# A change to a kernel

A Trainium2 kernel in Tile. Each change is traced through the code before it is run; then its result is given, and at the end why.

## The inputs

From the reference program:

~~~python
D_MODEL = 1024
BATCH = 1
SEQ = 256
DEPTH = 1
HEAD_DIM = 64
BRANCH_HEADS = 6
BRANCH_WIDTH = BRANCH_HEADS * HEAD_DIM
N_BRANCH = 5
MOBA_BLOCK = 256
MOBA_TOPK = 3
MOBA_QCHUNK = 64
DILATED_GROUPS = ((128, 1), (512, 4), (2048, 16))
N_DIL_GROUPS = 3
BAND = 128
FOX_BLOCK = 128
GDN_CHUNK = 64
CONV_K = 4
MEM_LEN = 256
MEM_HEADS = 4
MEM_HEAD_DIM = BRANCH_WIDTH // MEM_HEADS
A_QKV = 3 * BRANCH_WIDTH
B_QK = 2 * N_DIL_GROUPS * BRANCH_WIDTH
B_V = BRANCH_WIDTH
C_QKV = 3 * BRANCH_WIDTH
C_F = BRANCH_HEADS
D_QKV = 3 * BRANCH_WIDTH
D_BETA = BRANCH_HEADS
D_DECAY = BRANCH_HEADS
E_Q = BRANCH_WIDTH
Z_W = N_BRANCH * BRANCH_WIDTH
MERGE_W = N_BRANCH * D_MODEL
IN_SPLIT_SIZES = (A_QKV, B_QK, B_V, C_QKV, C_F, D_QKV, D_BETA, D_DECAY, E_Q, Z_W, MERGE_W)
D_IN = A_QKV + B_QK + B_V + C_QKV + C_F + D_QKV + D_BETA + D_DECAY + E_Q + Z_W + MERGE_W
DEEPNORM_ALPHA = (2 * DEPTH) ** 0.25
DEEPNORM_BETA = (8 * DEPTH) ** -0.25
NEG = -1e30
LN_EPS = 1e-5
RMS_EPS = 1e-6
def setup_inputs(seed: int = 0) -> dict:
    key = jax.random.key(seed)
    ks = jax.random.split(key, 16)
    nrm = jax.random.normal
    x = nrm(ks[0], (BATCH, SEQ, D_MODEL), jnp.float32)
    mem = nrm(ks[1], (BATCH, MEM_LEN, D_MODEL), jnp.float32)
    mem_ln_g = 1.0 + 0.02 * nrm(ks[2], (D_MODEL,), jnp.float32)
    mem_ln_b = 0.02 * nrm(ks[3], (D_MODEL,), jnp.float32)
    w_in = nrm(ks[4], (DEPTH, D_MODEL, D_IN), jnp.float32) * D_MODEL ** -0.5
    b_in = 0.02 * nrm(ks[5], (DEPTH, D_IN), jnp.float32)
    conv_w = nrm(ks[6], (DEPTH, CONV_K, D_QKV), jnp.float32) * CONV_K ** -0.5
    a_log = jnp.log(jax.random.uniform(ks[7], (DEPTH, BRANCH_HEADS), jnp.float32, 1.0, 16.0))
    dt = jnp.exp(jax.random.uniform(ks[8], (DEPTH, BRANCH_HEADS), jnp.float32, np.log(1e-3), np.log(1e-1)))
    dt_bias = dt + jnp.log(-jnp.expm1(-dt))
    gdn_norm_w = 1.0 + 0.02 * nrm(ks[9], (DEPTH, HEAD_DIM), jnp.float32)
    w_mem_kv = nrm(ks[10], (DEPTH, D_MODEL, 2 * BRANCH_WIDTH), jnp.float32) * D_MODEL ** -0.5
    w_branch = nrm(ks[11], (DEPTH, N_BRANCH, BRANCH_WIDTH, D_MODEL), jnp.float32) * (BRANCH_WIDTH ** -0.5 * DEEPNORM_BETA)
    w_out = nrm(ks[12], (DEPTH, D_MODEL, D_MODEL), jnp.float32) * (D_MODEL ** -0.5 * DEEPNORM_BETA)
    ln_g = 1.0 + 0.02 * nrm(ks[13], (DEPTH, D_MODEL), jnp.float32)
    ln_b = 0.02 * nrm(ks[14], (DEPTH, D_MODEL), jnp.float32)
    return {'x': x, 'mem': mem, 'mem_ln_g': mem_ln_g, 'mem_ln_b': mem_ln_b, 'w_in': w_in, 'b_in': b_in, 'conv_w': conv_w, 'a_log': a_log, 'dt_bias': dt_bias, 'gdn_norm_w': gdn_norm_w, 'w_mem_kv': w_mem_kv, 'w_branch': w_branch, 'w_out': w_out, 'ln_g': ln_g, 'ln_b': ln_b}
def setup_inputs(seed=0):
    import zlib
    import numpy as np
    out = dict(_drawn_inputs(seed))
    spreads = {}
    factors = {'mem': 5.7,
     'mem_ln_g': 8.0,
     'mem_ln_b': 24.464,
     'b_in': 8.0,
     'a_log': 2.93,
     'gdn_norm_w': 64.0,
     'w_mem_kv': 5.579,
     'ln_g': 7.523,
     'ln_b': 7.871}
    for name, (base, spread) in spreads.items():
        noise = np.random.default_rng([zlib.crc32(name.encode()), seed]).standard_normal(out[name].shape)
        drawn = base * np.exp(spread * noise) if base else spread * noise
        out[name] = jnp.asarray(drawn.astype(out[name].dtype))
    for name, factor in factors.items():
        out[name] = (out[name] * factor).astype(out[name].dtype)
    return out
~~~

## The kernel

This version passes the check below. Parts that the changes do not touch are left out, as marked.

~~~python
from contextlib import ExitStack
import numpy as np
import concourse.bass as bass
import concourse.tile as tile
from concourse import mybir
from concourse._compat import with_exitstack
F32 = mybir.dt.float32
F32R = mybir.dt.float32r
AF = mybir.ActivationFunctionType
ALU = mybir.AluOpType
AX = mybir.AxisListType
P = 128
S = 256
D = 1024
KD = 8
BW = 384
H = 6
HD = 64
NB = 5
BIG = 1.0e30
ALPHA = 2.0 ** 0.25
LN_EPS = 1e-5
RMS_EPS = 1e-6
MAGIC = 1.5 * 2.0 ** 17
QSCALE = {"cq": -0.125, "aq": -0.125, "bq0": -0.125, "bq1": -0.125, "bq2": -0.125, "eq": 96.0 ** -0.5}
ORDER = ("dk dq cq dv ck zc av za ak zd aq bq0 bk0 bk2 bq1 merge_a bk1 bv"
         " merge_c zb bq2 ze eq mk mv merge_b merge_d merge_e").split()
MERGES = [n for n in ORDER if n.startswith("merge")]
STREAMS = "base c levels solve b a gate_d cross norm".split()
LIVES = 3, 3, 2, 3
SIDE, GAP, LD, SA, NRAW, NHI = 3, 1, 4, 1, 7, 3
CW, WARM, NPR, FINE, LATE = 6, 7, 7, 1, 4
FM = (["dq", "dk", "dv", "zc", "cq", "ck", "za", "aq", "ak", "zb"]
      + ["bq0", "bk0", "bq1", "bk1", "bq2", "bk2", "ze", "eq", "mk", "zd"])
TM = ["av", "bv", "mv"]
BR = {"a": 0, "b": 1, "c": 2, "d": 3, "e": 4}
C_ID, C_TRI, C_ONE, C_LO, C_MA, C_MG1, C_MG2, C_MG3 = (
    0, 128, 256, 384, 385, 769, 1153, 1537)
C_N = 1921
def _consts():
# ... lines 41 to 45 left out
    def mask(ok):
        m = np.where(ok, 0.0, BIG)
        return np.concatenate([m[:P, :P], m[P:, :]], axis=1)
    t = np.arange(S)
    d = t[:, None] - t[None, :]
# ... lines 51 to 57 left out
def kernel_body(ctx: ExitStack, tc: tile.TileContext, T: dict, out: bass.AP):
    nc = tc.nc
    cpool = ctx.enter_context(tc.tile_pool(name="cpool", bufs=1))
    wpool = ctx.enter_context(tc.tile_pool(name="wpool", bufs=3))
    f3 = ctx.enter_context(tc.tile_pool(name="f3", bufs=16))
    big = ctx.enter_context(tc.tile_pool(name="big", bufs=2))
    sp = ctx.enter_context(tc.tile_pool(name="sp", bufs=4))
    ps = ctx.enter_context(tc.tile_pool(name="ps", bufs=2, space=bass.MemoryType.PSUM))
    dr = ctx.enter_context(tc.tile_pool(name="dr", bufs=1, space=bass.MemoryType.DRAM))
    V_, A_, PE, G_ = nc.vector, nc.scalar, nc.tensor, nc.gpsimd
    uid = [0]
    def nm(s):
        uid[0] += 1
        return f"{s}_{uid[0]}"
    def bigt(shape, dt=F32):
        return big.tile(shape, dt, tag="big", name=nm("big"))
    def f3t(dt=F32, shape=(P, 3, S)):
        return f3.tile(list(shape), dt, tag="f3", name=nm("f3"))
    def spt(tag, shape, dt=F32, bufs=None):
        return sp.tile(list(shape), dt, tag=tag, name=nm(tag), bufs=bufs)
    def ct(name, shape, dt=F32):
        return cpool.tile(list(shape), dt, name=name)
    def pst(tag, shape, bufs):
        return ps.tile(list(shape), F32, tag=tag, name=nm(tag), bufs=bufs)
    def mmps(shape=(P, S)):
        return pst("mm", shape, 3)
    def lgps(shape):
        return pst("lg", shape, 2)
    def tpps(shape):
        return pst("tp", shape, 2)
    def avps(shape):
        return pst("av", shape, 1)
    def split(hi, lo, src):
        A_.activation(hi, src, AF.Copy)
        V_.tensor_tensor(lo, src, hi.bitcast(F32), op=ALU.subtract)
    def mm3(pt, lh, ll, rh, rl, first, last, keep=False):
        for l, r, start, stop in ((lh, rh, first, False), (lh, rl, False, False), (ll, rh, False, last)):
            ins = PE.matmul(pt, l, r, start=start, stop=stop)
            if keep:
                tc.keep_in_program_order(ins)
    xhi, xlo = ct("xhi", (P, KD, S), F32R), ct("xlo", (P, KD, S), F32R)
    cst = ct("cst", (P, C_N))
    vb, vcb = ct("vb", (P, 2, BW)), ct("vcb", (P, BW + 18))
    bcol = ct("bcol", (P, T["bcol"].shape[1]))
    cw, cwh = ct("cw", (P, 9, 4)), ct("cwh", (P, 9, 4))
    adt, gnw, mgb = ct("adt", (P, 12)), ct("gnw", (P, 1)), ct("mgb", (P, 2, KD))
    yacc = ct("yacc", (P, KD, S))
    sc, fg, ngt, beta = ct("sc", (P, 2, 18)), ct("fg", (P, 2, 18)), ct("ngt", (P, 2, 18)), ct("beta", (P, 2, 6))
    R = {}
    def K(o, n=P):
        return cst[:, o:o + n]
    ident = K(C_ID)
    def b_col(name, m):
        i = FM.index(name) * 3 + m
        return bcol[:, i:i + 1]
    units = []
    class Unit:
        def __init__(self, src, n, chunks, after=None, before=None, parts=1):
            self.src, self.n, self.chunks, self.after, self.before = src, n, chunks, after, before
            self.parts = [slice(i * n // parts, (i + 1) * n // parts) for i in range(parts)]
        def load(self):
            self.r = wpool.tile([P, 1024], F32, tag="raw", name=nm("raw"), bufs=NRAW)
# ... lines 120 to 123 left out
        def split(self):
            self.h = wpool.tile([P, 1024], F32R, tag="hi", name=nm("hi"), bufs=NHI)
            self.l = wpool.tile([P, 1024], F32R, tag="lo", name=nm("lo"), bufs=NHI)
            for i, p in enumerate(self.parts):
                if self.before is not None:
                    self.before[1](i, len(self.parts))
                split(self.h[:, p], self.l[:, p], self.r[:, p])
    def need(name):
        while name is not None and name not in done:
# ... lines 133 to 137 left out
        def chunk(u, k0, k1):
            if k0 == 0:
                need(a)
                st["p"] = mmps()
            ahi, alo = (xhi, xlo) if a is None else (R["mhi"], R["mlo"])
            h, l = (t[:, :u.n].rearrange("p (k c) -> p k c", k=KD) for t in (u.h, u.l))
            for k in range(k0, k1):
                mm3(st["p"], h[:, k], l[:, k], ahi[:, k], alo[:, k], k == 0, k == KD - 1)
# ... lines 146 to 151 left out
    def tm_block(w, n, evac, a=None, before=None):
        st = {}
        def chunk(u, i, kk):
            ahi, alo = (xhi, xlo) if a is None else (R["mhi"], R["mlo"])
            if i == 0 and kk == 0:
                st["p"] = [mmps((P, n)) for _ in range(2)]
            h, l = (t[:, :u.n].rearrange("p (k c) -> p k c", k=2) for t in (u.h, u.l))
            k = 2 * i + kk
            for t in range(2):
                ts = slice(t * P, (t + 1) * P)
                mm3(st["p"][t], ahi[:, k, ts], alo[:, k, ts], h[:, kk], l[:, kk], k == 0, k == KD - 1)
        def after():
            for t in range(2):
                evac(st["p"][t], t)
        for i in range(4):
            units.append(Unit(w[:, i * 2 * n:(i + 1) * 2 * n], 2 * n,
                              [lambda u, i=i: chunk(u, i, 0), lambda u, i=i: chunk(u, i, 1)],
                              after if i == 3 else None,
                              None if before is None else [lambda j, n, i=i, f=f: f(i, j, n) for f in before],
                              2 if before is not None and i < FINE else 1))
    done = set()
    held = [0]
    side = []
    def flag(name):
        done.add(name)
    tick, ready = [0], {}
    def stepper(gens, n, force=False):
        k = 0
        for g in list(gens):
            if k == n:
                break
            if not force and ready.get(id(g), 0) > tick[0]:
                continue
            try:
                d = next(g)
                if d is not False:
                    k += 1
                    ready[id(g)] = tick[0] + (GAP if d is None else d)
            except StopIteration:
                gens.remove(g)
    def wait(*names):
        while not all(n in done for n in names):
            yield False
    xraw = {}
    def load_x(i, j, n):
        if i % 2 == 0 and j == 0:
            xraw["t"] = wpool.tile([P, 4, S], F32, tag="raw", name=nm("raw"), bufs=NRAW)
# ... lines 199 to 216 left out
    def consts():
        for _ in range(CW):
            yield 1
        nc.sync.dma_start(vcb, T["vcb"].to_broadcast([P, BW + 18]))
        nc.sync.dma_start(bcol, T["bcol"])
        nc.sync.dma_start(cw, T["convw"])
        nc.sync.dma_start(adt, T["adt"].to_broadcast([P, 12]))
        nc.sync.dma_start(cst[:, :C_MA], T["cst"][:, :C_MA])
        flag("consts")
    zero = ct("zero", (P, 512), mybir.dt.bfloat16)
    V_.memset(zero, 0.0)
    wup = pst("lg", (P, 512), 2)
    for _ in range(WARM):
        PE.matmul(wup, zero[:, 0:P], zero, start=True, stop=True)
    def scalars():
        yield from wait("sc")
        nc.sync.dma_start(cst[:, C_MA:], T["cst"][:, C_MA:])
        nc.sync.dma_start(gnw, T["gnw"])
        nc.sync.dma_start(mgb, T["mgb"])
        nc.sync.dma_start(vb, T["vb"].to_broadcast([P, 2, BW]))
        V_.tensor_scalar(cwh, cw, 0.5, None, op0=ALU.mult)
        hb = bcol[:, 3 * len(FM):]
        V_.tensor_scalar(hb, hb, 0.5, None, op0=ALU.mult)
        for n, f in [("z" + i, 0.5) for i in BR] + list(QSCALE.items()):
            i = FM.index(n) * 3
            V_.tensor_scalar(bcol[:, i:i + 3], bcol[:, i:i + 3], f, None, op0=ALU.mult)
        flag("bias")
        yield
        a, lp = ct("a", (P, 2, 12)), ct("lp", (P, 2, 12))
        e, s1, s2, ea = ct("e", (P, 24)), ct("s1", (P, 24)), ct("s2", (P, 24)), ct("ea", (P, 6))
        for t in range(2):
            V_.tensor_scalar(a[:, t, 0:6], sc[:, t, 0:6], -1.0, None, op0=ALU.mult)
            V_.tensor_tensor(a[:, t, 6:12], sc[:, t, 6:12], adt[:, 6:12], op=ALU.add)
        af, lpf = a.rearrange("p t c -> p (t c)"), lp.rearrange("p t c -> p (t c)")
        V_.scalar_tensor_tensor(e, af, -1.0, af, op0=ALU.mult, op1=ALU.max)
        A_.activation(beta, sc[:, :, 12:18], AF.Exp, scale=-1.0)
        A_.activation(ea, adt[:, 0:6], AF.Exp)
        yield
        A_.activation(e, e, AF.Exp, scale=-1.0)
        V_.tensor_scalar(beta, beta, 1.0, None, op0=ALU.add)
        V_.reciprocal(beta, beta)
        V_.tensor_scalar(ea, ea, -1.0, None, op0=ALU.mult)
        yield
        V_.tensor_scalar(s1, e, 2.0, None, op0=ALU.add)
        V_.reciprocal(s1, s1)
        V_.tensor_tensor(s1, s1, e, op=ALU.mult)
        V_.tensor_tensor(s2, s1, s1, op=ALU.mult)
        V_.tensor_scalar(lpf, s2, 2.0 / 17, None, op0=ALU.mult)
        for n in (15, 13, 11, 9, 7, 5, 3):
            V_.scalar_tensor_tensor(lpf, lpf, 2.0 / n, s2, op0=ALU.add, op1=ALU.mult)
        V_.scalar_tensor_tensor(lpf, lpf, 2.0, s1, op0=ALU.add, op1=ALU.mult)
        V_.scalar_tensor_tensor(lpf, af, 0.0, lpf, op0=ALU.max, op1=ALU.add)
        yield
        for t in range(2):
            V_.tensor_scalar(fg[:, t, 0:6], lp[:, t, 0:6], -1.0, None, op0=ALU.mult)
            V_.tensor_tensor(lp[:, t, 6:12], lp[:, t, 6:12], ea, op=ALU.mult)
            V_.tensor_scalar(fg[:, t, 6:12], lp[:, t, 6:12], MAGIC, -MAGIC, op0=ALU.add, op1=ALU.add)
            V_.tensor_tensor(fg[:, t, 12:18], lp[:, t, 6:12], fg[:, t, 6:12], op=ALU.subtract)
        yield
        pt = tpps((P, 2, 18))
        PE.matmul(pt[:, 0], K(C_TRI), fg[:, 0], start=True, stop=True)
        PE.matmul(pt[:, 1], K(C_ONE), fg[:, 0], start=True, stop=False)
        PE.matmul(pt[:, 1], K(C_TRI), fg[:, 1], start=False, stop=True)
        p2 = tpps((18, S))
        PE.matmul(p2, fg[:, 0], K(C_TRI, 256), start=True, stop=False)
        PE.matmul(p2[:, P:], fg[:, 1], K(C_TRI), start=False, stop=True)
        yield
        V_.tensor_scalar(ngt, pt, -1.0, None, op0=ALU.mult)
        grow = ct("grow", (18, S))
        V_.tensor_copy(grow, p2)
        R["gscr"] = dr.tile([18, S], F32, name="gscr")
        yield
        nc.sync.dma_start(R["gscr"], grow)
        flag("scalars")
    dconv = {}
    def d_block(key, name):
        ci = FM.index(name) * 3
        def conv(xp, m):
            yield from wait("bias")
            w = cwh[:, ci + m]
            y = spt("yc", (P, S), bufs=2)
# ... lines 298 to 326 left out
    def d_front():
        ssd, sqd = ct("ssd", (P, 2, 2, 6)), ct("sqd", (P, 2, 2, 6))
        rq, cj = ct("rq", (P, 2, 6)), ct("cj", (P, 2, 6))
        R["rq"] = rq
        for qi, key in ((1, "k"), (0, "q")):
            yield from wait((key, 2))
            for t in range(2):
                pt = tpps((P, 3, P))
# ... lines 335 to 341 left out
        V_.tensor_scalar(ssd, ssd, RMS_EPS, None, op0=ALU.add)
        yield from wait("scalars", ("v", 2))
        A_.activation(sqd, ssd, AF.Sqrt)
        V_.reciprocal(cj, ssd[:, 1])
        V_.tensor_tensor(cj, cj, beta, op=ALU.mult)
        yield
        V_.reciprocal(rq, sqd[:, 0])
        V_.tensor_scalar(rq, rq, 0.125, None, op0=ALU.mult)
        W = R["V"] = f3t(shape=(P, 2, 6, HD))
        for t in range(2):
            pt = tpps((P, 6, HD))
            for m in range(3):
                PE.transpose(pt[:, 2 * m:2 * m + 2], dconv["v"][:, m, t * P:(t + 1) * P], ident)
            yield
            V_.tensor_tensor(W[:, t], pt, sqd[:, 1, t, :, None].to_broadcast([P, 6, HD]), op=ALU.mult)
        AT, PT = bigt([P, 18, P]), bigt([P, 18, P])
        R["AT"], R["PT"] = AT, PT
        Gs = {}
        def rows(h):
            Gs[h] = G = spt("gr", (P, 2, S), bufs=2)
            for x in range(2):
                r0 = 6 + 6 * x + h
                nc.sync.dma_start(G[:, x], R["gscr"][r0:r0 + 1].to_broadcast([P, S]))
        rows(0)
        rows(1)
        yield
        yield
        yield
        def head(h):
            m, r = h // 2, slice((h % 2) * 64, (h % 2) * 64 + 64)
            E = spt("pr", (P, 3, P), bufs=NPR)
            G = Gs.pop(h)
            V_.scalar_tensor_tensor(E[:, 0:2], G[:, 0], ngt[:, 0, 6 + h:7 + h], G[:, 1], op0=ALU.add, op1=ALU.add)
            V_.scalar_tensor_tensor(E[:, 2], G[:, 0, P:], ngt[:, 1, 6 + h:7 + h], G[:, 1, P:], op0=ALU.add, op1=ALU.add)
            G_.affine_select(E[:, 0::2], E[:, 0::2], pattern=[[0, 2], [1, P]], compare_op=ALU.is_ge,
                             fill=-BIG, base=0, channel_multiplier=-1)
            yield
            kT, qT = dconv["k"][r, m], dconv["q"][r, m]
            pts = []
            for rhs in (kT, qT):
                pt = lgps((P, 3, P))
                PE.matmul(pt[:, 0:2], kT[:, 0:P], rhs, start=True, stop=True)
                PE.matmul(pt[:, 2], kT[:, P:], rhs[:, P:], start=True, stop=True)
                pts.append(pt)
            yield
            A_.activation(E[:, 0:2], E[:, 0:2], AF.Exp, bias=ngt[:, 0, 12 + h:13 + h])
            A_.activation(E[:, 2], E[:, 2], AF.Exp, bias=ngt[:, 1, 12 + h:13 + h])
            if h + 2 < H:
                rows(h + 2)
            yield
            for pt, dst in zip(pts, (AT, PT)):
                V_.scalar_tensor_tensor(dst[:, h:h + 13:12], pt[:, 0:2], cj[:, 0, h:h + 1], E[:, 0:2], op0=ALU.mult, op1=ALU.mult)
                V_.scalar_tensor_tensor(dst[:, 6 + h], pt[:, 2], cj[:, 1, h:h + 1], E[:, 2], op0=ALU.mult, op1=ALU.mult)
                yield
        for h in range(H):
            yield from head(h)
        flag("AT")
    def d_base():
        yield from wait("AT")
        AT = R["AT"]
        ascr = dr.tile([8, 12, 16, 16], F32, name="ascr")
        t16, u16 = ct("t16", (96, 16, 16)), ct("u16", (96, 16, 16))
        a16, tmp = ct("a16", (96, 16, 16)), ct("tmp16", (96, 225))
        Tc, Uc = R["Tc"], R["Uc"] = spt("pr", (P, 12, 32), bufs=NPR), f3t(shape=(P, 12, 64))
        G_.memset(Tc, 0.0)
        G_.memset(Uc, 0.0)
        for b in range(8):
            r = slice(16 * b, 16 * b + 16)
            nc.sync.dma_start(ascr[b].rearrange("g j c -> j g c"), AT[r, 0:12, r])
            if b % 2:
                yield
        V_.memset(t16, 0.0)
        V_.memset(t16.rearrange("p i c -> p (i c)")[:, 0::17], 1.0)
        yield
        nc.sync.dma_start(a16, ascr.rearrange("b g j c -> (b g) j c"))
        for _ in range(4):
            yield
        for i in range(1, 16):
            pr = tmp[:, :i * i].rearrange("p (c j) -> p c j", c=i)
            V_.tensor_tensor(pr, t16[:, 0:i, 0:i].rearrange("p j c -> p c j"),
                             a16[:, 0:i, i][:, None, :].to_broadcast([96, i, i]), op=ALU.mult)
            V_.tensor_reduce(t16[:, i, 0:i], pr, axis=AX.X, op=ALU.add, negate=True)
            if i % 2 or i > 8:
                yield
        V_.tensor_copy(u16, t16.rearrange("p i c -> p c i"))
        yield
        scrs = []
        for src in (t16, u16):
            scr = dr.tile([8, 12, 16, 16], F32, name=nm("scr"))
            nc.sync.dma_start(scr.rearrange("b g j c -> (b g) j c"), src)
            scrs.append(scr)
        for _ in range(3):
            yield
        for b in range(8):
            r = slice(16 * b, 16 * b + 16)
            for scr, dst, n in zip(scrs, (Tc, Uc), (2, 4)):
                c = slice(16 * (b % n), 16 * (b % n) + 16)
                nc.sync.dma_start(dst[r, :, c], scr[b].rearrange("g j c -> j g c"))
            yield
        for _ in range(3):
            yield
        flag("base")
    def d_levels():
        yield from wait("base")
        AT, Tc, Uc = R["AT"], R["Tc"], R["Uc"]
        y = tpps((P, 12, 16))
# ... lines 448 to 488 left out
    def d_solve():
        yield from wait("levels")
        AT, PT, Uc, V = R["AT"], R["PT"], R["Uc"], R["V"]
        W = f3t(shape=(P, 2, 6, HD))
        def solve(g):
            hs, hsl = range(3 * g, 3 * g + 3), slice(3 * g, 3 * g + 3)
            for t in range(2):
# ... lines 496 to 502 left out
                for b in range(2):
                    r = slice(64 * b, 64 * b + 64)
                    if b == 1:
                        pt = tpps((P, 3, HD))
                        for x, h in enumerate(hs):
                            PE.matmul(pt[r, x], AT[0:64, 6 * t + h, r], W[0:64, t, h], start=True, stop=True)
                        yield
                        V_.tensor_tensor(V[r, t, hsl], V[r, t, hsl], pt[r], op=ALU.subtract)
                        yield
                    pt = tpps((P, 3, HD))
                    for x, h in enumerate(hs):
                        PE.matmul(pt[r, x], Uc[r, 6 * t + h], V[r, t, h], start=True, stop=True)
                    yield
                    V_.tensor_copy(W[r, t, hsl], pt[r])
                    yield
        live = [solve(0), solve(1)]
        while live:
            stepper(live, 2)
            yield 1
        od = R["od"] = f3t(shape=(P, 2, 6, HD))
        rq = R["rq"]
        for t in range(2):
            pt = lgps((P, 6, HD))
            for h in range(H):
                if t == 0:
                    PE.matmul(pt[:, h], PT[:, h], W[:, 0, h], start=True, stop=True)
                else:
                    PE.matmul(pt[:, h], PT[:, 12 + h], W[:, 0, h], start=True, stop=False)
                    PE.matmul(pt[:, h], PT[:, 6 + h], W[:, 1, h], start=False, stop=True)
                if h % 2:
                    yield
            V_.tensor_tensor(od[:, t], pt, rq[:, t, :, None].to_broadcast([P, 6, HD]), op=ALU.mult)
            yield
            sq = spt("pr", (P, 6, HD), bufs=NPR)
            A_.activation(sq, od[:, t], AF.Square)
            yield
            ss = spt("ss", (P, 6), bufs=2)
            V_.tensor_reduce(ss, sq, axis=AX.X, op=ALU.add)
            V_.tensor_scalar(ss, ss, 1.0 / HD, RMS_EPS, op0=ALU.mult, op1=ALU.add)
            yield
            A_.activation(ss, ss, AF.Sqrt)
            yield
            V_.reciprocal(ss, ss)
            V_.tensor_tensor(od[:, t], od[:, t], ss[:, :, None].to_broadcast([P, 6, HD]), op=ALU.mult)
        flag("od")
    def z_block(br):
        def evac(p, m, b):
            if m == 0:
# ... lines 551 to 559 left out
        fm_block("z" + br, evac)
    def gate(oT, zs, m, dst, scalar=None):
        g = spt("og", (P, S), bufs=2)
        if scalar is None:
            V_.tensor_tensor(g, oT, zs[:, m], op=ALU.mult)
        else:
            V_.scalar_tensor_tensor(g, oT, scalar, zs[:, m], op0=ALU.mult, op1=ALU.mult)
        yield
        split(dst[0][:, m], dst[1][:, m], g)
    def proj_qk(name, scale):
        def evac(p, m, b):
            if m == 0:
                R[name] = f3t()
            A_.activation(R[name][:, m], p, AF.Identity, bias=b, scale=1.0 if scale is None else scale)
            if m == 2:
                flag(name)
        fm_block(name, evac)
    def proj_v(name, i):
        def evac(p, t):
            if t == 0:
                R[name] = f3t(shape=(P, 2, BW))
            V_.tensor_tensor(R[name][:, t], p, vb[:, i], op=ALU.add)
            if t == 1:
                flag(name)
        tm_block(T["wt"][TM.index(name)], BW, evac)
    SL = ((0, slice(0, P)), (1, slice(P, 384)))
    def attend(br, groups, vname, maskf, width):
        yield from wait("z" + br, vname, *[n for g in groups for n in g])
        v, zs = R[vname], R["z" + br]
        dst = R["og" + br] = (f3t(F32R), f3t(F32R))
        avt = {}
        ng = len(groups)
        def head(h):
            m, r = h // 2, slice((h % 2) * 64, (h % 2) * 64 + 64)
            mx, sm_ = spt("mx", (P, 2, ng), bufs=4), spt("sm", (P, 2, ng), bufs=4)
            L = []
            for g, (qn, kn) in enumerate(groups):
                q, k = R[qn], R[kn]
                mk = yield from maskf(h, g)
                pt = lgps((P, 384))
                PE.matmul(pt[:, 0:P], q[r, m, 0:P], k[r, m, 0:P], start=True, stop=True)
                PE.matmul(pt[:, P:], q[r, m, P:], k[r, m], start=True, stop=True)
                yield
                l = spt("pr", (P, 384), bufs=NPR)
                for t, sl in SL:
                    V_.tensor_tensor_reduce(l[:, sl], pt[:, sl], mk[:, sl], 1.0, 3.0e38, ALU.add, ALU.min, mx[:, t, g:g + 1])
                L.append(l)
            if ng > 1:
                mm_ = spt("mm", (P, 2), bufs=4)
                V_.tensor_reduce(mm_, mx, axis=AX.X, op=ALU.min)
            else:
                mm_ = mx[:, :, 0]
            yield
            for g, l in enumerate(L):
                for t, sl in SL:
                    A_.activation(l[:, sl], l[:, sl], AF.Exp, bias=mm_[:, t:t + 1], scale=-1.0, accum_out=sm_[:, t, g:g + 1])
                yield
                if g:
                    V_.tensor_tensor(L[0], L[0], l, op=ALU.add)
            rs = spt("rs", (P, 2), bufs=4)
            if ng > 1:
                V_.tensor_reduce(rs, sm_, axis=AX.X, op=ALU.add)
                V_.reciprocal(rs, rs)
            else:
                V_.reciprocal(rs, sm_[:, :, 0])
            l = L[0]
            for t, sl in SL:
                V_.tensor_scalar(l[:, sl], l[:, sl], rs[:, t:t + 1], None, op0=ALU.mult)
            yield
            pt = tpps((P, 3, P))
            for x in range(3):
                PE.transpose(pt[:, x], l[:, x * P:(x + 1) * P], ident)
            yield
            pT = spt("pT", (P, 3, P), bufs=3)
            A_.activation(pT, pt, AF.Copy)
            yield
            if h % 2 == 0:
                avt[m] = avps((P, S))
            av = avt[m]
            vs = slice(h * HD, h * HD + HD)
            PE.matmul(av[r], v[:, 0, vs], pT[:, 0:2], start=True, stop=False)
            PE.matmul(av[r, P:], v[:, 1, vs], pT[:, 2], start=False, stop=True)
            if h % 2 == 1:
                yield
                yield from gate(av, zs, m, dst)
        todo = [head(h) for h in range(H)]
        live = []
        while todo or live:
            while todo and len(live) < width:
                live.append(todo.pop(0))
            stepper(live, width)
            yield 1
        flag("og" + br)
    def mask_c(h, g):
        mf = spt("mf", (P, 384), bufs=2)
        nc.sync.dma_start(mf[:, P:], R["gscr"][h:h + 1].to_broadcast([P, S]))
        yield
        yield
        yield
        V_.scalar_tensor_tensor(mf[:, 0:P], mf[:, P:2 * P], ngt[:, 0, h:h + 1], K(C_MA), op0=ALU.add, op1=ALU.add)
        V_.scalar_tensor_tensor(mf[:, P:], mf[:, P:], ngt[:, 1, h:h + 1], K(C_MA + P, S), op0=ALU.add, op1=ALU.add)
        return mf
    def mask_s(o):
        def f(h, g):
            return K(o[g], 384)
            yield
        return f
    st, mv, rstd = ct("st", (P, 2, 2, 6)), ct("mv", (P, 2, 2)), ct("rstd", (P, 2))
    def mem_norm():
        yield from wait("bk2", "od")
        held[0] = 2
        yield
# ... lines 672 to 674 left out
        mr = [wpool.tile([P, 1024], F32, tag="raw", name=nm("raw"), bufs=NRAW) for _ in range(2)]
        for t in range(2):
            nc.sync.dma_start(mr[t], T["mem"][t * P:(t + 1) * P])
        for _ in range(6):
            yield
# ... lines 680 to 701 left out
        held[0] = 0
# ... lines 703 to 712 left out
    def evac_ve(p, t):
        if t == 0:
            R["ve"] = f3t(shape=(P, 2, BW))
        A_.activation(R["ve"][:, t], p, AF.Copy)
        if t == 1:
            flag("ve")
    def token_gate(o, zs, br, scalar=None):
        dst = R["og" + br] = (f3t(F32R), f3t(F32R))
        for m in range(3):
            pt = tpps((P, S))
            for t in range(2):
                PE.transpose(pt[:, t * P:(t + 1) * P], o[:, t, m * P:(m + 1) * P], ident)
            yield
            yield from gate(pt, zs, m, dst, scalar)
        flag("og" + br)
    HQ = [[(0, 0, 96)], [(0, 96, 128), (1, 0, 64)], [(1, 64, 128), (2, 0, 32)], [(2, 0, 128)]]
    def cross():
        yield from wait("ze", "eq", "ve")
        ke, kp, qe, ve = R["ke"], R["kp"], R["eq"], R["ve"]
        oe = f3t(shape=(P, 2, BW))
        avt, smt = {}, {}
        def head(t, h):
            if h == 0:
                smt[t] = spt("sme", (P, 4), bufs=2)
            pt = lgps((P, S))
            parts = HQ[h]
            for i, (m, a0, a1) in enumerate(parts):
                krhs = kp if (h == 3) else ke[:, m]
                PE.matmul(pt, qe[a0:a1, m, t * P:(t + 1) * P], krhs[a0:a1], start=i == 0, stop=i == len(parts) - 1)
            yield
            mxe = spt("mxe", (P, 1), bufs=3)
            V_.tensor_reduce(mxe, pt, axis=AX.X, op=ALU.max, negate=True)
            yield
            pe = spt("pr", (P, S), bufs=NPR)
            A_.activation(pe, pt, AF.Exp, bias=mxe, accum_out=smt[t][:, h:h + 1])
            yield
            p2 = tpps((P, 2, P))
            for x in range(2):
                PE.transpose(p2[:, x], pe[:, x * P:(x + 1) * P], ident)
            yield
            pT = spt("pT", (P, 2, P), bufs=3)
            A_.activation(pT, p2, AF.Copy)
            yield
            if h == 0:
                avt[t] = avps((P, 4, 96))
            for x in range(2):
                PE.matmul(avt[t][:, h], pT[:, x], ve[:, x, h * 96:(h + 1) * 96], start=x == 0, stop=x == 1)
            if h == 3:
                yield
                rse = spt("rse", (P, 4), bufs=2)
                V_.reciprocal(rse, smt[t])
                V_.tensor_tensor(oe[:, t].rearrange("p (h d) -> p h d", h=4), avt[t],
                                 rse[:, :, None].to_broadcast([P, 4, 96]), op=ALU.mult)
        todo = [head(t, h) for t in range(2) for h in range(4)]
        live = []
        while todo or live:
            while todo and len(live) < LIVES[3]:
                live.append(todo.pop(0))
            stepper(live, LIVES[3])
            yield 1
        yield from token_gate(oe, R["ze"], "e")
    def d_gate():
        yield from wait("od", "zd")
        yield from token_gate(R["od"].rearrange("p t h d -> p t (h d)"), R["zd"], "d", gnw)
    yhl = []
    def merge_branch(br, first, last):
        n = BR[br]
        for d in range(KD):
            st_ = {}
# ... lines 782 to 788 left out
            def chunk(u, st_=st_):
                need("og" + br)
                gh, gl = R["og" + br]
                p = st_["p"] = mmps()
                h, l = (t[:, :u.n].rearrange("p (k c) -> p k c", k=3) for t in (u.h, u.l))
                for k in range(3):
                    mm3(p, h[:, k], l[:, k], gh[:, k], gl[:, k], k == 0, k == 2)
# ... lines 796 to 807 left out
    fin = {}
    late = []
    class Late(Unit):
        def split(self):
            self.h, self.l = [f3t(F32R, (P, 512)) for _ in range(2)], [f3t(F32R, (P, 512)) for _ in range(2)]
            for c in range(2):
                split(self.h[c], self.l[c], self.r[:, c * 512:(c + 1) * 512])
    def late_units():
        for k in (6, 7):
            units.append(Late(T["wo"][:, k * 1024:(k + 1) * 1024], 1024, []))
            late.append((units[-1], k))
    def out_units():
        PC = [((0, 512), (512, 1024)), ((0, 512), (512, 768), (768, 1024))]
        def out_mm(u, k, t, i, first, last):
            lo, hi = PC[t][i]
            ts = slice(t * P, (t + 1) * P)
            yh, yl = (y[:, k % 3, ts] for y in yhl[k // 3])
            if k > 5:
                h, l = (x[lo // 512][:, lo % 512:lo % 512 + hi - lo] for x in (u.h, u.l))
            else:
                h, l = u.h[:, lo:hi], u.l[:, lo:hi]
            mm3(fin["p"][t][i][:, :hi - lo], yh, yl, h, l, first, last, keep=not first)
        def chunk(u, k, t):
            if k == 0 and t == 0:
                fin["p"] = [[pst("lg", (P, 512), 2), pst("lg", (P, 512), 2)],
                            [pst("tp", (P, 512), 2), pst("tp", (P, 512), 2), mmps((P, 512))]]
                warm = spt("warm", (P, 1), bufs=1)
                A_.activation(warm, yhl[2][0][:, 1, 0:1].bitcast(F32), AF.Sqrt, scale=0.0, bias=0.0)
            if k < 3:
                for i in range(len(PC[t])):
                    out_mm(u, k, t, i, k == 0, False)
            elif t == 0:
                late.append((u, k))
        for k in range(6):
            units.append(Unit(T["wo"][:, k * 1024:(k + 1) * 1024], 1024,
                              [lambda u, k=k: chunk(u, k, 0), lambda u, k=k: chunk(u, k, 1)]))
        def finish():
            xres, lngb = R["xres"], R["lngb"]
            st2 = [ct(f"st{t}", (P, len(PC[t]), 6)) for t in range(2)]
            def norm(t):
                V_.bn_aggr(mv[:, t], st2[t].rearrange("p c s -> p (c s)"))
                rs = rstd[:, t:t + 1]
                V_.tensor_scalar(rs, mv[:, t, 1:2], LN_EPS, None, op0=ALU.add)
                A_.activation(rs, rs, AF.Sqrt)
# ... lines 852 to 866 left out
    def load_res():
        yield from wait("ogd", "ve")
        xres = R["xres"] = bigt([P, 2, D])
        nc.sync.dma_start(xres, T["x"].rearrange("(t p) d -> p t d", p=P))
        lngb = R["lngb"] = bigt([P, 2, D])
        nc.sync.dma_start(lngb, T["lngb"].to_broadcast([P, 2, D]))
        for _ in range(8):
# ... lines 874 to 940 left out
    def fm(m):
        n = m.shape[1] // P
        return m.reshape(KD, P, n, P).transpose(1, 2, 0, 3).reshape(P, n * 1024)
# ... lines 944 to 966 left out
def kernel(**inputs):
# ... lines 968 to 971 left out
    for name, a in _layout(inputs).items():
        arrays[f"in_{name}_dram"] = a
        T[name] = nc.dram_tensor(f"in_{name}_dram", a.shape, mybir.dt.from_np(a.dtype), kind="ExternalInput").ap()
    out = nc.dram_tensor("out_0_dram", (S, D), F32, kind="ExternalOutput").ap()
# ... lines 976 to 980 left out
~~~

## The check

Each version is built for the chip and then run in the instruction-level simulator with its race detector on. The run must end, and the outputs must be finite and agree with the reference within bounds. A version can fail by a data race, a semaphore race, a deadlock, NaN or inf, wrong values, a read of memory that it has not written, or a refusal by the build. The simulator fills memory that was never written with NaN and refuses most reads of bytes that still belong to an earlier tile. Tile gives a tile its slot at its first write; tiles of one tag take their slots in the order in which the code first writes them, while other ready work may be reordered; a deadlock over slots is found when the kernel is built. The race detector takes semaphore waits and drains, with what follows from them, as order. Queue order serves between TensorE's matmuls and transposes, except in the row-tile case below; on another engine it does not order a compute instruction's write after an earlier compute instruction's read, whatever the distance. It also counts as data races, when nothing orders them, two engines on one PSUM bank and 32-partition quadrant, reads included; two matmuls from different row tiles of one tiling mode into one bank and quadrant; and two Pool instructions in which different Q7 cores both read or both write the same 16 partitions, the cores being counted from each operand's start partition. A wait on an engine's compute instruction covers its earlier compute instructions. Most reads of SBUF or PSUM bytes last written under another tensor's name are refused, padding included.

## Change 1, to the kernel above

~~~diff
--- before.py
+++ after.py
@@ -27,7 +27,7 @@
          " merge_c zb bq2 ze eq mk mv merge_b merge_d merge_e").split()
 MERGES = [n for n in ORDER if n.startswith("merge")]
 STREAMS = "base c levels solve b a gate_d cross norm".split()
-LIVES = 3, 3, 2, 3
+LIVES = 2, 2, 1, 2
 SIDE, GAP, LD, SA, NRAW, NHI = 3, 1, 4, 1, 7, 3
 CW, WARM, NPR, FINE, LATE = 6, 7, 7, 1, 4
 FM = (["dq", "dk", "dv", "zc", "cq", "ck", "za", "aq", "ak", "zb"]
@@ -81,8 +81,8 @@
         return ps.tile(list(shape), F32, tag=tag, name=nm(tag), bufs=bufs)
     def mmps(shape=(P, S)):
         return pst("mm", shape, 3)
-    def lgps(shape):
-        return pst("lg", shape, 2)
+    def lgps():
+        return pst("lg", (P, 2, 512), 1)
     def tpps(shape):
         return pst("tp", shape, 2)
     def avps(shape):
@@ -95,6 +95,12 @@
             ins = PE.matmul(pt, l, r, start=start, stop=stop)
             if keep:
                 tc.keep_in_program_order(ins)
+    def together(*products):
+        for i, (pt, l, r, start, stop) in enumerate(products):
+            ins = PE.matmul(pt, l, r, start=start, stop=stop)
+            if i:
+                tc.keep_in_program_order(ins)
+    HR = (slice(0, 64), slice(64, 128))
     xhi, xlo = ct("xhi", (P, KD, S), F32R), ct("xlo", (P, KD, S), F32R)
     cst = ct("cst", (P, C_N))
     vb, vcb = ct("vb", (P, 2, BW)), ct("vcb", (P, BW + 18))
@@ -225,9 +231,9 @@
         flag("consts")
     zero = ct("zero", (P, 512), mybir.dt.bfloat16)
     V_.memset(zero, 0.0)
-    wup = pst("lg", (P, 512), 2)
+    wup = lgps()
     for _ in range(WARM):
-        PE.matmul(wup, zero[:, 0:P], zero, start=True, stop=True)
+        PE.matmul(wup[:, 0], zero[:, 0:P], zero, start=True, stop=True)
     def scalars():
         yield from wait("sc")
         nc.sync.dma_start(cst[:, C_MA:], T["cst"][:, C_MA:])
@@ -357,44 +363,52 @@
         AT, PT = bigt([P, 18, P]), bigt([P, 18, P])
         R["AT"], R["PT"] = AT, PT
         Gs = {}
-        def rows(h):
-            Gs[h] = G = spt("gr", (P, 2, S), bufs=2)
-            for x in range(2):
-                r0 = 6 + 6 * x + h
-                nc.sync.dma_start(G[:, x], R["gscr"][r0:r0 + 1].to_broadcast([P, S]))
+        def rows(m):
+            for h in (2 * m, 2 * m + 1):
+                Gs[h] = G = spt("gr", (P, 2, S), bufs=2)
+                for x in range(2):
+                    r0 = 6 + 6 * x + h
+                    nc.sync.dma_start(G[:, x], R["gscr"][r0:r0 + 1].to_broadcast([P, S]))
         rows(0)
-        rows(1)
-        yield
-        yield
-        yield
-        def head(h):
-            m, r = h // 2, slice((h % 2) * 64, (h % 2) * 64 + 64)
-            E = spt("pr", (P, 3, P), bufs=NPR)
-            G = Gs.pop(h)
-            V_.scalar_tensor_tensor(E[:, 0:2], G[:, 0], ngt[:, 0, 6 + h:7 + h], G[:, 1], op0=ALU.add, op1=ALU.add)
-            V_.scalar_tensor_tensor(E[:, 2], G[:, 0, P:], ngt[:, 1, 6 + h:7 + h], G[:, 1, P:], op0=ALU.add, op1=ALU.add)
-            G_.affine_select(E[:, 0::2], E[:, 0::2], pattern=[[0, 2], [1, P]], compare_op=ALU.is_ge,
-                             fill=-BIG, base=0, channel_multiplier=-1)
-            yield
-            kT, qT = dconv["k"][r, m], dconv["q"][r, m]
-            pts = []
-            for rhs in (kT, qT):
-                pt = lgps((P, 3, P))
-                PE.matmul(pt[:, 0:2], kT[:, 0:P], rhs, start=True, stop=True)
-                PE.matmul(pt[:, 2], kT[:, P:], rhs[:, P:], start=True, stop=True)
-                pts.append(pt)
-            yield
-            A_.activation(E[:, 0:2], E[:, 0:2], AF.Exp, bias=ngt[:, 0, 12 + h:13 + h])
-            A_.activation(E[:, 2], E[:, 2], AF.Exp, bias=ngt[:, 1, 12 + h:13 + h])
-            if h + 2 < H:
-                rows(h + 2)
-            yield
-            for pt, dst in zip(pts, (AT, PT)):
-                V_.scalar_tensor_tensor(dst[:, h:h + 13:12], pt[:, 0:2], cj[:, 0, h:h + 1], E[:, 0:2], op0=ALU.mult, op1=ALU.mult)
-                V_.scalar_tensor_tensor(dst[:, 6 + h], pt[:, 2], cj[:, 1, h:h + 1], E[:, 2], op0=ALU.mult, op1=ALU.mult)
+        yield
+        yield
+        yield
+        def pair(m):
+            hs = (2 * m, 2 * m + 1)
+            Es = []
+            for h in hs:
+                E = spt("pr", (P, 3, P), bufs=NPR)
+                G = Gs.pop(h)
+                V_.scalar_tensor_tensor(E[:, 0:2], G[:, 0], ngt[:, 0, 6 + h:7 + h], G[:, 1], op0=ALU.add, op1=ALU.add)
+                V_.scalar_tensor_tensor(E[:, 2], G[:, 0, P:], ngt[:, 1, 6 + h:7 + h], G[:, 1, P:], op0=ALU.add, op1=ALU.add)
+                G_.affine_select(E[:, 0::2], E[:, 0::2], pattern=[[0, 2], [1, P]], compare_op=ALU.is_ge,
+                                 fill=-BIG, base=0, channel_multiplier=-1)
+                Es.append(E)
                 yield
-        for h in range(H):
-            yield from head(h)
+            if m < 2:
+                rows(m + 1)
+            k, q = dconv["k"][:, m], dconv["q"][:, m]
+            lg = lgps()[:, :, :384].rearrange("p x (b c) -> p x b c", b=3)
+            pts = [[lg[:, x] for x in range(2)], [tpps((P, 3, P)) for _ in hs]]
+            mms = []
+            for rhs, pt in zip((k, q), pts):
+                mms += [(pt[x][:, 0:2], k[HR[x], 0:P], rhs[HR[x]], True, True) for x in range(2)]
+                mms += [(pt[x][:, 2], k[HR[x], P:], rhs[HR[x], P:], True, True) for x in range(2)]
+            together(*mms)
+            yield
+            for x, h in enumerate(hs):
+                E = Es[x]
+                A_.activation(E[:, 0:2], E[:, 0:2], AF.Exp, bias=ngt[:, 0, 12 + h:13 + h])
+                A_.activation(E[:, 2], E[:, 2], AF.Exp, bias=ngt[:, 1, 12 + h:13 + h])
+            yield
+            for i, dst in enumerate((AT, PT)):
+                for x, h in enumerate(hs):
+                    pt, E = pts[i][x], Es[x]
+                    V_.scalar_tensor_tensor(dst[:, h:h + 13:12], pt[:, 0:2], cj[:, 0, h:h + 1], E[:, 0:2], op0=ALU.mult, op1=ALU.mult)
+                    V_.scalar_tensor_tensor(dst[:, 6 + h], pt[:, 2], cj[:, 1, h:h + 1], E[:, 2], op0=ALU.mult, op1=ALU.mult)
+                    yield
+        for m in range(3):
+            yield from pair(m)
         flag("AT")
     def d_base():
         yield from wait("AT")
@@ -521,8 +535,9 @@
             yield 1
         od = R["od"] = f3t(shape=(P, 2, 6, HD))
         rq = R["rq"]
+        lg = lgps()[:, :, :384].rearrange("p t (h d) -> p t h d", h=6)
         for t in range(2):
-            pt = lgps((P, 6, HD))
+            pt = lg[:, t]
             for h in range(H):
                 if t == 0:
                     PE.matmul(pt[:, h], PT[:, h], W[:, 0, h], start=True, stop=True)
@@ -584,65 +599,73 @@
         tm_block(T["wt"][TM.index(name)], BW, evac)
     SL = ((0, slice(0, P)), (1, slice(P, 384)))
     def attend(br, groups, vname, maskf, width):
-        yield from wait("z" + br, vname, *[n for g in groups for n in g])
+        yield from wait("z" + br, vname)
         v, zs = R[vname], R["z" + br]
         dst = R["og" + br] = (f3t(F32R), f3t(F32R))
-        avt = {}
         ng = len(groups)
-        def head(h):
-            m, r = h // 2, slice((h % 2) * 64, (h % 2) * 64 + 64)
-            mx, sm_ = spt("mx", (P, 2, ng), bufs=4), spt("sm", (P, 2, ng), bufs=4)
-            L = []
+        def pair(m):
+            mx, sm_ = [[spt(n, (P, 2, ng), bufs=6) for _ in range(2)] for n in ("mx", "sm")]
+            L = [[], []]
             for g, (qn, kn) in enumerate(groups):
-                q, k = R[qn], R[kn]
-                mk = yield from maskf(h, g)
-                pt = lgps((P, 384))
-                PE.matmul(pt[:, 0:P], q[r, m, 0:P], k[r, m, 0:P], start=True, stop=True)
-                PE.matmul(pt[:, P:], q[r, m, P:], k[r, m], start=True, stop=True)
+                yield from wait(qn, kn)
+                q, k = R[qn][:, m], R[kn][:, m]
+                mk = yield from maskf(m, g)
+                lg = lgps()
+                pts = [lg[:, x, :384] for x in range(2)]
+                together(*[(pts[x][:, 0:P], q[HR[x], 0:P], k[HR[x], 0:P], True, True) for x in range(2)],
+                         *[(pts[x][:, P:], q[HR[x], P:], k[HR[x]], True, True) for x in range(2)])
                 yield
-                l = spt("pr", (P, 384), bufs=NPR)
+                for x in range(2):
+                    l = spt("pr", (P, 384), bufs=NPR)
+                    for t, sl in SL:
+                        V_.tensor_tensor_reduce(l[:, sl], pts[x][:, sl], mk[x][:, sl], 1.0, 3.0e38, ALU.add, ALU.min, mx[x][:, t, g:g + 1])
+                    L[x].append(l)
+                    if x == 0:
+                        yield
+            mms = []
+            for x in range(2):
+                if ng > 1:
+                    mm_ = spt("mm", (P, 2), bufs=4)
+                    V_.tensor_reduce(mm_, mx[x], axis=AX.X, op=ALU.min)
+                else:
+                    mm_ = mx[x][:, :, 0]
+                mms.append(mm_)
+            yield
+            for g in range(ng):
+                for x in range(2):
+                    l = L[x][g]
+                    for t, sl in SL:
+                        A_.activation(l[:, sl], l[:, sl], AF.Exp, bias=mms[x][:, t:t + 1], scale=-1.0, accum_out=sm_[x][:, t, g:g + 1])
+                    yield
+                    if g:
+                        V_.tensor_tensor(L[x][0], L[x][0], l, op=ALU.add)
+            for x in range(2):
+                rs = spt("rs", (P, 2), bufs=4)
+                if ng > 1:
+                    V_.tensor_reduce(rs, sm_[x], axis=AX.X, op=ALU.add)
+                    V_.reciprocal(rs, rs)
+                else:
+                    V_.reciprocal(rs, sm_[x][:, :, 0])
+                l = L[x][0]
                 for t, sl in SL:
-                    V_.tensor_tensor_reduce(l[:, sl], pt[:, sl], mk[:, sl], 1.0, 3.0e38, ALU.add, ALU.min, mx[:, t, g:g + 1])
-                L.append(l)
-            if ng > 1:
-                mm_ = spt("mm", (P, 2), bufs=4)
-                V_.tensor_reduce(mm_, mx, axis=AX.X, op=ALU.min)
-            else:
-                mm_ = mx[:, :, 0]
-            yield
-            for g, l in enumerate(L):
-                for t, sl in SL:
-                    A_.activation(l[:, sl], l[:, sl], AF.Exp, bias=mm_[:, t:t + 1], scale=-1.0, accum_out=sm_[:, t, g:g + 1])
-                yield
-                if g:
-                    V_.tensor_tensor(L[0], L[0], l, op=ALU.add)
-            rs = spt("rs", (P, 2), bufs=4)
-            if ng > 1:
-                V_.tensor_reduce(rs, sm_, axis=AX.X, op=ALU.add)
-                V_.reciprocal(rs, rs)
-            else:
-                V_.reciprocal(rs, sm_[:, :, 0])
-            l = L[0]
-            for t, sl in SL:
-                V_.tensor_scalar(l[:, sl], l[:, sl], rs[:, t:t + 1], None, op0=ALU.mult)
-            yield
-            pt = tpps((P, 3, P))
-            for x in range(3):
-                PE.transpose(pt[:, x], l[:, x * P:(x + 1) * P], ident)
-            yield
-            pT = spt("pT", (P, 3, P), bufs=3)
-            A_.activation(pT, pt, AF.Copy)
-            yield
-            if h % 2 == 0:
-                avt[m] = avps((P, S))
-            av = avt[m]
-            vs = slice(h * HD, h * HD + HD)
-            PE.matmul(av[r], v[:, 0, vs], pT[:, 0:2], start=True, stop=False)
-            PE.matmul(av[r, P:], v[:, 1, vs], pT[:, 2], start=False, stop=True)
-            if h % 2 == 1:
-                yield
-                yield from gate(av, zs, m, dst)
-        todo = [head(h) for h in range(H)]
+                    V_.tensor_scalar(l[:, sl], l[:, sl], rs[:, t:t + 1], None, op0=ALU.mult)
+            yield
+            pts = [tpps((P, 3, P)) for _ in range(2)]
+            for pt, l in zip(pts, L):
+                for x in range(3):
+                    PE.transpose(pt[:, x], l[0][:, x * P:(x + 1) * P], ident)
+            yield
+            pT = [spt("pT", (P, 3, P), bufs=4) for _ in range(2)]
+            for x in range(2):
+                A_.activation(pT[x], pts[x], AF.Copy)
+            yield
+            av = avps((P, S))
+            vs = [slice((2 * m + x) * HD, (2 * m + x + 1) * HD) for x in range(2)]
+            together(*[(av[HR[x]], v[:, 0, vs[x]], pT[x][:, 0:2], True, False) for x in range(2)],
+                     *[(av[HR[x], P:], v[:, 1, vs[x]], pT[x][:, 2], False, True) for x in range(2)])
+            yield
+            yield from gate(av, zs, m, dst)
+        todo = [pair(m) for m in range(3)]
         live = []
         while todo or live:
             while todo and len(live) < width:
@@ -650,18 +673,20 @@
             stepper(live, width)
             yield 1
         flag("og" + br)
-    def mask_c(h, g):
-        mf = spt("mf", (P, 384), bufs=2)
-        nc.sync.dma_start(mf[:, P:], R["gscr"][h:h + 1].to_broadcast([P, S]))
-        yield
-        yield
-        yield
-        V_.scalar_tensor_tensor(mf[:, 0:P], mf[:, P:2 * P], ngt[:, 0, h:h + 1], K(C_MA), op0=ALU.add, op1=ALU.add)
-        V_.scalar_tensor_tensor(mf[:, P:], mf[:, P:], ngt[:, 1, h:h + 1], K(C_MA + P, S), op0=ALU.add, op1=ALU.add)
-        return mf
+    def mask_c(m, g):
+        mfs = [spt("mf", (P, 384), bufs=4) for _ in range(2)]
+        for h, mf in zip((2 * m, 2 * m + 1), mfs):
+            nc.sync.dma_start(mf[:, P:], R["gscr"][h:h + 1].to_broadcast([P, S]))
+        yield
+        yield
+        yield
+        for h, mf in zip((2 * m, 2 * m + 1), mfs):
+            V_.scalar_tensor_tensor(mf[:, 0:P], mf[:, P:2 * P], ngt[:, 0, h:h + 1], K(C_MA), op0=ALU.add, op1=ALU.add)
+            V_.scalar_tensor_tensor(mf[:, P:], mf[:, P:], ngt[:, 1, h:h + 1], K(C_MA + P, S), op0=ALU.add, op1=ALU.add)
+        return mfs
     def mask_s(o):
-        def f(h, g):
-            return K(o[g], 384)
+        def f(m, g):
+            return [K(o[g], 384)] * 2
             yield
         return f
     st, mv, rstd = ct("st", (P, 2, 2, 6)), ct("mv", (P, 2, 2)), ct("rstd", (P, 2))
@@ -731,39 +756,47 @@
         ke, kp, qe, ve = R["ke"], R["kp"], R["eq"], R["ve"]
         oe = f3t(shape=(P, 2, BW))
         avt, smt = {}, {}
-        def head(t, h):
-            if h == 0:
+        def pair(t, g):
+            if g == 0:
                 smt[t] = spt("sme", (P, 4), bufs=2)
-            pt = lgps((P, S))
-            parts = HQ[h]
-            for i, (m, a0, a1) in enumerate(parts):
-                krhs = kp if (h == 3) else ke[:, m]
-                PE.matmul(pt, qe[a0:a1, m, t * P:(t + 1) * P], krhs[a0:a1], start=i == 0, stop=i == len(parts) - 1)
-            yield
-            mxe = spt("mxe", (P, 1), bufs=3)
-            V_.tensor_reduce(mxe, pt, axis=AX.X, op=ALU.max, negate=True)
-            yield
-            pe = spt("pr", (P, S), bufs=NPR)
-            A_.activation(pe, pt, AF.Exp, bias=mxe, accum_out=smt[t][:, h:h + 1])
-            yield
-            p2 = tpps((P, 2, P))
-            for x in range(2):
-                PE.transpose(p2[:, x], pe[:, x * P:(x + 1) * P], ident)
-            yield
-            pT = spt("pT", (P, 2, P), bufs=3)
-            A_.activation(pT, p2, AF.Copy)
-            yield
-            if h == 0:
+            lg = lgps()
+            hs = (2 * g, 2 * g + 1)
+            for x, h in enumerate(hs):
+                parts = HQ[h]
+                for i, (m, a0, a1) in enumerate(parts):
+                    krhs = kp if (h == 3) else ke[:, m]
+                    PE.matmul(lg[:, x, :S], qe[a0:a1, m, t * P:(t + 1) * P], krhs[a0:a1], start=i == 0, stop=i == len(parts) - 1)
+            yield
+            mxe = spt("mxe", (P, 2), bufs=3)
+            V_.tensor_reduce(mxe, lg[:, :, :S], axis=AX.X, op=ALU.max, negate=True)
+            yield
+            pes = []
+            for x, h in enumerate(hs):
+                pe = spt("pr", (P, S), bufs=NPR)
+                A_.activation(pe, lg[:, x, :S], AF.Exp, bias=mxe[:, x:x + 1], accum_out=smt[t][:, h:h + 1])
+                pes.append(pe)
+            yield
+            p2 = tpps((P, 2, 2, P))
+            for pe, pt in zip(pes, (p2[:, 0], p2[:, 1])):
+                for x in range(2):
+                    PE.transpose(pt[:, x], pe[:, x * P:(x + 1) * P], ident)
+            yield
+            pT = [spt("pT", (P, 2, P), bufs=4) for _ in hs]
+            for i in range(2):
+                A_.activation(pT[i], p2[:, i], AF.Copy)
+            yield
+            if g == 0:
                 avt[t] = avps((P, 4, 96))
-            for x in range(2):
-                PE.matmul(avt[t][:, h], pT[:, x], ve[:, x, h * 96:(h + 1) * 96], start=x == 0, stop=x == 1)
-            if h == 3:
+            for i, h in enumerate(hs):
+                for x in range(2):
+                    PE.matmul(avt[t][:, h], pT[i][:, x], ve[:, x, h * 96:(h + 1) * 96], start=x == 0, stop=x == 1)
+            if g == 1:
                 yield
                 rse = spt("rse", (P, 4), bufs=2)
                 V_.reciprocal(rse, smt[t])
                 V_.tensor_tensor(oe[:, t].rearrange("p (h d) -> p h d", h=4), avt[t],
                                  rse[:, :, None].to_broadcast([P, 4, 96]), op=ALU.mult)
-        todo = [head(t, h) for t in range(2) for h in range(4)]
+        todo = [pair(t, g) for t in range(2) for g in range(2)]
         live = []
         while todo or live:
             while todo and len(live) < LIVES[3]:
@@ -829,7 +862,8 @@
             mm3(fin["p"][t][i][:, :hi - lo], yh, yl, h, l, first, last, keep=not first)
         def chunk(u, k, t):
             if k == 0 and t == 0:
-                fin["p"] = [[pst("lg", (P, 512), 2), pst("lg", (P, 512), 2)],
+                lg = lgps()
+                fin["p"] = [[lg[:, 0], lg[:, 1]],
                             [pst("tp", (P, 512), 2), pst("tp", (P, 512), 2), mmps((P, 512))]]
                 warm = spt("warm", (P, 1), bufs=1)
                 A_.activation(warm, yhl[2][0][:, 1, 0:1].bitcast(F32), AF.Sqrt, scale=0.0, bias=0.0)
~~~

### Trace

1. The hunks in order.
 - `LIVES`: 3,3,2,3 becomes 2,2,1,2.
 - `lgps`: two (P, ·) tiles of tag "lg" become one (P, 2, 512) tile with bufs 1, 4 KiB per partition.
 - `together` and `HR` are new: PE order and the partition halves.
 - `wup`: the warm-up writes `wup[:, 0]`.
 - `d_front`: `head(h)` becomes `pair(m)`. It touches tags "gr", "pr", "lg" and two "tp" tiles.
 - `d_solve`: one "lg" tile serves both `t`.
 - `attend`: `pair(m)`. Tags "mx"/"sm" go to bufs 6 and "pT" to 4. The "lg" halves feed two "pr" tiles, with a `yield` between them.
 - `mask_c`/`mask_s` return two masks; "mf" goes to bufs 4.
 - `cross`: `pair(t, g)`. "mxe" is (P, 2) and `p2` is (P, 2, 2, P).
 - `out_units`: the two `fin` banks come from one "lg" tile.

2. PSUM space. "mm" takes 3 banks, "tp" 2, "av" 1, and "lg" 2 × 2 KiB = 2 banks, which makes 8 of 8. `p2` is 2·2·128·4 = 2048 bytes, one bank. `lg[:, x, :384]` covers 1536 bytes inside bank x, so no matmul output crosses a bank. Space closes.

3. `wup[:, 0]` is a 512-column fp32 output in one bank; `wup[:, 1]` is never written. Does anything read it? Later `lgps()` tiles write what they read: `attend` reads columns 0:384 after `[:, 0:P]` and `[:, P:]`, and `cross` reads `:S` of both halves. No unwritten read is visible.

4. Row tiles in `d_front`. `k[HR[0]]` occupies array rows 0–63 and `k[HR[1]]` rows 64–127, so two may run at once. The Trainium skill's PSUM page says different row tiles may not write one bank and quadrant at the same time. The products go to `lg[:, 0]`, `lg[:, 1]`, then again one per bank, and the `q` products go to two separate "tp" tiles. Each bank sees one row tile only. Closed by `pts = [[lg[:, x] for x in range(2)], [tpps((P, 3, P)) for _ in hs]]`.

5. `d_front` data. For m=0, E0 and E1 consume `Gs[0]`, `Gs[1]`, then `rows(1)` fills two "gr" tiles, and `if m < 2` stops after m=1. Both old G tiles have had their reads emitted, so two slots suffice. `E` is written before "lg" and needs nothing from it. For m=2 the targets are `h:h+13:12` = 4, 16 and 5, 17, plus 10 and 11, so all 18 blocks are covered. Once "lg" is written, its release needs only AT writes; no new "pr" tile comes between.

6. `d_solve` now holds the only "lg" tile across the `sq` allocation of `t = 0`. Does the release depend on `sq` getting a "pr" slot? The release needs the `t = 1` matmuls and `V_.tensor_tensor(od[:, t], pt, ...)`. These read PT, W and rq and write od, none of which depends on `sq`. Work that is ready may pass a blocked instruction, so no cycle appears there.

7. `av` in `attend`. `av[HR[0]]` and `av[HR[1]]` are column halves in one bank, each with K = 128, so they are one row tile. The start flag of each clears only its own two quadrants. The sequence is x0 start, x1 start, x0 accumulate on `P:`, x1 accumulate on `P:`, so no partial sum loses its bits. Closed.

8. The single "lg" slot in `attend`, at width 2. `live = [pair(0), pair(1)]` and `stepper(live, width)` advances both in each call. The call sites passing `width` are left out. `LIVES` holds 2,2,1 besides the `LIVES[3]` that `cross` names, so a width of 2 for some branch is what the constants indicate. A plain `yield` sets `ready` to `tick + GAP`, GAP = 1, equally for both, and `wait(qn, kn)` yields alike in both while names are missing. The two pairs therefore move in lockstep.

9. Trip by trip for ng = 1, with A = pair(0) and B = pair(1).
 - Step s: A emits its `together` into lg_A, then B emits its `together` into lg_B.
 - Step s+1: A emits `tensor_tensor_reduce` into l_A0 from `pts[0]` and stops at `if x == 0: yield`. B then does the same into l_B0.
 - Step s+2: A emits l_A1, B emits l_B1.
 The code's first writes are lg_A, lg_B for "lg", and l_A0, l_B0, l_A1, l_B1 for "pr". "mx" has the same order: mx_A0, mx_B0, mx_A1, mx_B1.

10. Can this order be carried out? l_B0 reads lg_B. lg_B needs the one "lg" slot, which is free only after every reader of lg_A, including the x = 1 reduce that writes l_A1. l_A1 is the third "pr" tile in code order and must be first written after l_B0, since tiles of one tag are first written in code order. The cycle is: l_B0 waits for lg_B, lg_B for the release of lg_A, that release for l_A1, and l_A1 for l_B0. The 7 "pr" slots do not help, because the order blocks and not the count. "mx" closes the same cycle even with bufs 6.

11. Is the same cycle open in the earlier form? There each head evacuated its "lg" tile into one `l` in a single step, with order lg_A, lg_B, lg_C and l_A, l_B, l_C. l_A needs nothing later, so lg_A frees before lg_C. The inversion comes from splitting the evacuation over a `yield` while two pairs are live.

12. Does `mask_c` break the lockstep? Both pairs spend three yields there, and its four "mf" tiles fit bufs 4, so step 9 repeats. `mask_s` returns without yielding. A width-1 branch runs one pair at a time: with ng = 3 it holds 6 of the 7 "pr" slots, and each group's two evacuations follow their "lg" before the next group's "lg" is written. Within that branch the order closes.

13. `cross` at width 2. Order: lg_A, lg_B; mxe_A, mxe_B; then both "pr" tiles of A in one step, then both of B. mxe_B waits for lg_B, thus for A's two activations. A's "pr" tiles come first in their tag and need only mxe_A. No inversion. The reduce over `lg[:, :, :S]` gives (P, 2) into `mxe`, matching shapes.

14. `out_units`: `lg[:, 0]` and `lg[:, 1]` replace two tiles, and `PC[0]` has two 512-wide pieces, one bank each. SBUF grows in "pT", "mf", "mx" and "sm" by a few KiB; the total cannot be formed from the printed lines.

15. Weighing. Layout, row tiles and flags hold up. The fault met first is the slot cycle of steps 9 and 10, which follows from the lockstep of two live pairs and is independent of timing. Its remaining uncertainty is the unprinted `width` argument. The forecast is a deadlock over slots, found at the build.

Verdict before the run: it deadlocks (chance of passing: 14 in 100).

### Result

The version deadlocked.

~~~text
DeadlockException: Deadlock detected!
Tile lg_190_1176 (needed by I-1177, InstMatmult from kernel.py::100) is waiting for a slot of tag 'lg' of pool 'ps' (bufs=1); all of that tag's slots are held by lg_189_1167.
Tile mf_247_1442 (needed by I-1444, InstDMACopy from kernel.py::679) is waiting for a slot of tag 'mf' of pool 'sp' (bufs=4); all of that tag's slots are held by mf_179_1120, mf_184_1127, mf_185_1128, mf_246_1441.
Tile mm_286_1641 (needed by I-1642, InstMatmult from kernel.py::95) is waiting for a slot of tag 'mm' of pool 'ps' (bufs=3); all of that tag's slots are held by mm_253_1475, mm_271_1538, mm_277_1582.
Tile hi_298_1730 (needed by I-1732, InstActivation from kernel.py::91) is waiting for a slot of tag 'hi' of pool 'wpool' (bufs=3); all of that tag's slots are held by hi_275_1578, hi_284_1637, hi_292_1688.
Tile raw_318_1882 (needed by I-1883, InstDMACopy from kernel.py::129) is waiting for a slot of tag 'raw' of pool 'wpool' (bufs=7); all of that tag's slots are held by raw_274_1576, raw_283_1635, raw_291_1686, raw_297_1728, raw_303_1769, raw_310_1806, raw_314_1844.
If the tiles on a line above must be live at the same time, raise bufs= for their tag or give some of them another tag.
  line 1010, in kernel: with tile.TileContext(nc, schedule_with_timeline_sim=True) as tc:
~~~

## Trying a fix

Step 10's cycle: `lg_190` waits on `lg_189`, whose second mask `mf_179` is still held. A repair must keep each "lg" write and its "pr" evacuations contiguous in code. `cross` spreads them likewise; `attend` also spreads its two "tp" tiles and "pT" copies, so both are mended.

~~~diff
--- before.py
+++ after.py
@@ -615,5 +615,4 @@
                 together(*[(pts[x][:, 0:P], q[HR[x], 0:P], k[HR[x], 0:P], True, True) for x in range(2)],
                          *[(pts[x][:, P:], q[HR[x], P:], k[HR[x]], True, True) for x in range(2)])
-                yield
                 for x in range(2):
                     l = spt("pr", (P, 384), bufs=NPR)
@@ -621,6 +620,4 @@
                         V_.tensor_tensor_reduce(l[:, sl], pts[x][:, sl], mk[x][:, sl], 1.0, 3.0e38, ALU.add, ALU.min, mx[x][:, t, g:g + 1])
                     L[x].append(l)
-                    if x == 0:
-                        yield
             mms = []
             for x in range(2):
@@ -655,5 +652,4 @@
                 for x in range(3):
                     PE.transpose(pt[:, x], l[0][:, x * P:(x + 1) * P], ident)
-            yield
             pT = [spt("pT", (P, 3, P), bufs=4) for _ in range(2)]
             for x in range(2):
@@ -767,8 +763,6 @@
                     krhs = kp if (h == 3) else ke[:, m]
                     PE.matmul(lg[:, x, :S], qe[a0:a1, m, t * P:(t + 1) * P], krhs[a0:a1], start=i == 0, stop=i == len(parts) - 1)
-            yield
             mxe = spt("mxe", (P, 2), bufs=3)
             V_.tensor_reduce(mxe, lg[:, :, :S], axis=AX.X, op=ALU.max, negate=True)
-            yield
             pes = []
             for x, h in enumerate(hs):
~~~

No other pair or stream can now write a "pr" tile between an "lg" write and its evacuation, so the single slot is released by work earlier in code than the next "lg" tile. No tile grows. What remains is the count of 7 "pr" slots when the three-group branch meets another stream, the "av" slot with "og" across streams, and faults in left-out lines that the deadlock hid. The local argument outweighs these. Chance of passing: 77 in 100.

The patched version passed the check.

The run confirms the cure under the check; nothing was run on a chip. "must keep each "lg" write and its "pr" evacuations contiguous" is too strong: dropping the inner `yield` alone reverses no order between two pairs. Neither "No other pair or stream can now write" nor "earlier in code than the next "lg" tile" holds for `d_front` and `d_solve`: their reads of "lg" still follow yields, at which another stream may be stepped. The `cross` and `pT` hunks are unproven singly. The patch gives up the interleaving in code of matmuls or transposes with their evacuations.

## Why change 1 failed

The rule that decides the case is given with the check: Tile gives a slot at a tile's first write, and tiles of one tag are first written in the order in which the code writes them. A free slot in `pr` is therefore no help to a tile whose predecessor in code order is blocked. Before the change, each head wrote a single `l` per score tile in one step, and `lg` had two slots.

On a chip. The build stops while the instructions are being ordered, so no program exists and nothing reaches a chip.

The trace in hindsight. The forecast was right. Steps 9 and 10 decided it. Step 8 rested on left-out call sites for `width`; the adjacent score tiles in the message, with masks of both their pairs held, fit two live pairs. Step 10's remark that the count of `pr` slots does not help fits the message, which lists no wait for a `pr` slot. Its claim that `mx` closes the same cycle follows from the code, but the message does not confirm it. The run that passed showed no second fault.

To carry over. When generators stepped in turn share a tag with fewer slots than the tiles they have in use together, write out the first-write order of every tag filled while those slots are held. A yield between two evacuations of one tile can place a sibling's tile, which waits for such a slot, ahead of the write that frees it.
